# A change to a kernel

A Trainium2 kernel in Tile. Each change is traced through the code before it is run; then its result is given, and at the end why.

## The inputs

From the reference program:

~~~python
D_MODEL = 1024
BATCH = 1
SEQ = 1024
DEPTH = 1
DEC_BATCH = 8
DEC_SEQ = 8
PAST_LEN = 2048
PAGE_SIZE = 128
N_HEADS_SB = 8
HEAD_DIM = 64
D_SB = N_HEADS_SB * HEAD_DIM
D_CONV = D_MODEL - D_SB
D_IN = 3 * D_SB + 2 * D_CONV
CONV_W = 31
FFN_CONV_W = 3
D_FF = 2816
Q_BLOCK = 128
LN_EPS = 1e-5
ALPHA = (2.0 * DEPTH) ** 0.25
BETA_INIT = (8.0 * DEPTH) ** -0.25
SB_BIAS_HI = -1.0
SB_BIAS_LO = -8.0
kernel_name = 'stickbreak_conformer_hybrid_step'
_first_inputs = setup_inputs
_narrow_inputs = setup_inputs
~~~

The reference program's inputs, by name, type and shape:

~~~text
x_prompt: float32 [1, 1024, 1024]
x_sample: float32 [8, 8, 1024]
cache_k: float32 [1, 160, 128, 8, 64]
cache_v: float32 [1, 160, 128, 8, 64]
state_conv: float32 [1, 8, 30, 512]
state_ffn: float32 [1, 8, 2, 2816]
page_table: int32 [8, 16]
c_prompt: float32 [1, 1024]
c_sample: float32 [8, 1024]
w_ada: float32 [1, 1024, 6144]
b_ada: float32 [1, 6144]
w_in: float32 [1, 1024, 2560]
sb_bias: float32 [1, 8]
w_dw: float32 [1, 31, 512]
b_dw: float32 [1, 512]
cln_g: float32 [1, 512]
cln_b: float32 [1, 512]
gn_sb: float32 [1, 512]
gn_conv: float32 [1, 512]
w_out: float32 [1, 1024, 1024]
ln1_g: float32 [1, 1024]
ln1_b: float32 [1, 1024]
w_up: float32 [1, 1024, 5632]
w_fdw: float32 [1, 3, 2816]
b_fdw: float32 [1, 2816]
w_down: float32 [1, 2816, 1024]
ln2_g: float32 [1, 1024]
ln2_b: float32 [1, 1024]
~~~

## The kernel

This version passes the check below. Parts that the changes do not touch are left out, as marked.

~~~python
from contextlib import ExitStack
import numpy as np
import concourse.bass as bass
import concourse.tile as tile
from concourse import mybir
F32 = mybir.dt.float32
F32R = mybir.dt.float32r
BF = mybir.dt.bfloat16
I32 = mybir.dt.int32
AF = mybir.ActivationFunctionType
OP = mybir.AluOpType
PSUM = bass.MemoryType.PSUM
DRAM = bass.MemoryType.DRAM
D = 1024
TP = 1024
TS = 64
T = TP + TS
KT = 8
NFF = 22
ALPHA = 2.0 ** 0.25
EPS = 1e-5
CH = ((0, 384), (384, 768), (768, T))
CHA = ((0, 378), (378, 756), (756, T))
NPG = 16
# ... lines 25 to 30 stand in the diff
               ("maskq", 128), ("colmask", 128), ("rowhi", 1), ("rowlo", 1), ("masks", 512)):
    CST[_n] = (_at, _at + _w)
    _at += _w
NCST = _at
VEC = {}
_at = 0
for _n, _w in (("bada", 32), ("b_dw", 4), ("cln_g", 4), ("cln_b", 4), ("gn_conv", 4), ("gn_sb", 4),
               ("ln1_g", 8), ("ln1_b", 8), ("b_fdw", 22), ("w_fdw", 66), ("w_dw", 124), ("sbk", 8),
               ("sbs", 1), ("s9", 9)):
    VEC[_n] = (_at, _at + _w)
    _at += _w
NVEC = _at
def shape_constants():
    c = np.zeros((128, NCST), np.float32)
    r = np.arange(128)
    def put(n, a):
        c[:a.shape[0], CST[n][0]:CST[n][1]] = a
    put("ident", np.eye(128))
    put("negtri", np.where(r[:, None] == 0, 1.0, -1.0 * (r[:, None] >= r[None, :])))
    put("ntri", -1.0 * (r[:, None] >= r[None, :]))
    put("blk64", (r[:, None] // 64 == r[None, :] // 64) / 64.0)
    put("o512", np.full((128, 128), 1.0 / 512))
# ... lines 53 to 63 left out
def body(nc, tc, d):
    V, A, G, PE, SY = nc.vector, nc.scalar, nc.gpsimd, nc.tensor, nc.sync
    class Open:
        def __init__(self, **kw):
            kw.setdefault("bufs", 1)
            kw.setdefault("reuse_waits", "tile")
            self.cm = tc.tile_pool(**kw)
            self.p = self.cm.__enter__()
        def tile(self, shape, dt, name, bufs=None, tag=None):
            return self.p.tile(shape, dt, name=name, tag=tag or name, **({"bufs": bufs} if bufs else {}))
        def close(self):
            self.cm.__exit__(None, None, None)
    per = Open(name="per")
    rawp = Open(name="rawp")
    drp = Open(name="drp", space=DRAM)
    catp = Open(name="catp", side="right")
    cvp = Open(name="cvp", side="right")
    upp = Open(name="upp", side="right")
    csp = Open(name="csp")
    wsp = Open(name="wsp")
    hpool = Open(name="hpool")
    stp = Open(name="stp")
    def raw(shape):
        return rawp.tile(shape, F32, "raw", bufs=3)
    vec = per.tile([128, NVEC], F32, "vec")
    SY.dma_start(vec, d["vec"])
    def vc(n, i=0, j=None, k=1):
        a = VEC[n][0] + i
        return vec[:, a:a + (k if j is None else j - i)]
    cst = csp.tile([128, NCST], F32, "cst")
    cs = csp.tile([128, KT, 32], F32, "cs")
    cin = csp.tile([128, KT, 9], F32, "cin")
    SY.dma_start(cin, d["cT"])
    def ck(n):
        return cst[:, CST[n][0]:CST[n][1]]
    epsc = per.tile([128, 1], F32, "epsc")
    V.memset(epsc, EPS)
    V.memset(cs, 0.0)
    A.activation(cs[:, :, 0:9], cin, AF.Sigmoid)
    V.tensor_mul(cs[:, :, 0:9], cs[:, :, 0:9], cin)
    mod = per.tile([128, 4, KT, 9], F32, "mod")
    ident = per.tile([128, 128], F32, "ident")
    qscr = drp.tile([4, 128, T], F32, "qscr")
# ... lines 107 to 113 stand in the diff
    HL = hpool.tile([128, KT, T], F32R, "HL")
    catt = catp.tile([128, 4, T], F32, "catt")
    ring = [0]
    XB = 4
    xdma = []
    def ada_unit(st, j):
        P = psA.tile([128, 256], F32, "pa", bufs=1)
        r = []
        for half in range(2):
            t = catt[:, ring[0] % 4, 0:1024].rearrange("p (k c) -> p k c", k=4)
            ring[0] += 1
            with ExitStack() as es:
                if st:
                    es.enter_context(tc.issue_after(xdma[-1]))
                SY.dma_start(t, d["w_ada"][st * 8 + j, half])
            r.append(t)
        for kk in range(4):
            for half in range(2):
                PE.matmul(P[32 * kk:32 * kk + 32, :], cs[:, half * 4 + kk, :], r[half][:, kk, :],
                          start=half == 0, stop=half == 1)
        ps = stp.tile([128, 256], F32, "ps", bufs=2)
        V.tensor_copy(ps, P)
        if st < 2:
            Q = psA.tile([128, 2, 16], F32, "pb", bufs=1)
            for v in range(2):
                PE.matmul(Q[:, v, 0:9], ps[:, 128 * v:128 * v + 128], vc("s9", 0, 9), start=True, stop=True)
            for v in range(2):
                b = vc("bada", (2 * st + v) * 8 + j)
                if v == 0:
                    V.tensor_scalar(mod[:, 2 * st, j, :], Q[:, 0, 0:9], b, None, op0=OP.add)
                else:
                    V.tensor_scalar(mod[:, 2 * st + 1, j, :], Q[:, 1, 0:9], b, 1.0, op0=OP.add, op1=OP.add)
        else:
            Q = psA.tile([128, 256], F32, "pb", bufs=1)
            PE.matmul(Q[0:9, :], vc("s9", 0, 9), ps, start=True, stop=True)
            br = stp.tile([9, 2, 128], F32, "br", bufs=2)
            SY.dma_start(br, d["bg"][:, 128 * j:128 * j + 128].unsqueeze(0).to_broadcast([9, 2, 128]))
            V.scalar_tensor_tensor(br, Q[0:9, :].rearrange("p (v c) -> p v c", v=2), 1.0, br, op0=OP.add, op1=OP.add)
            G.dma_start(gscr[:, :, 128 * j:128 * j + 128], br)
    def split(x, hi, lo):
        A.activation(hi, x, AF.Copy)
        V.tensor_sub(lo, x, hi)
    def make_h(j):
        x = stp.tile([128, T], F32, "xT", bufs=XB)
        xdma.append(SY.dma_start(x, d["xT"][:, j, :]).ins)
        V.tensor_scalar(x[:, 0:TP], x[:, 0:TP], mod[:, 1, j, 0:1], mod[:, 0, j, 0:1], op0=OP.mult, op1=OP.add)
        xs = x[:, TP:T].rearrange("p (b t) -> p b t", t=8)
        V.tensor_tensor(xs, xs, mod[:, 1, j, 1:9].unsqueeze(2).to_broadcast([128, 8, 8]), op=OP.mult)
        V.tensor_tensor(xs, xs, mod[:, 0, j, 1:9].unsqueeze(2).to_broadcast([128, 8, 8]), op=OP.add)
        split(x, HH[:, j, :], HL[:, j, :])
    def wsplit(src, pool, bufs, after=None):
        r = raw([128, 1024])
        with ExitStack() as es:
            if after is not None:
                es.enter_context(tc.issue_after(after))
            SY.dma_start(r, src)
        h = pool.tile([128, 1024], F32R, "whi", bufs=bufs)
        l = pool.tile([128, 1024], F32R, "wlo", bufs=bufs)
        split(r, h, l)
        return h, l
    def mm_kt(ps, w, kt, XH, XL, CH, chunks=(0, 1, 2)):
        h, l = w
        for wt, xt, first, last in ((h, XH, True, False), (h, XL, False, False), (l, XH, False, True)):
            for c in chunks:
                a, b = CH[c]
                PE.matmul(ps[:, c, 0:b - a], wt[:, 128 * kt:128 * kt + 128], xt[:, kt, a:b],
                          start=first and kt == 0, stop=last and kt == KT - 1)
    def win_load(m):
        return wsplit(d["w_in"][m], wsp, 2, xdma[-1] if len(xdma) == KT else None)
# ... lines 183 to 186 left out
    def glu(c, pg, pa):
        sg = stp.tile([128, T], F32, "st", bufs=3)
        up = upp.tile([128, 30 + TP], F32, f"up{c}")
        us = upp.tile([128, 8, 38], F32, f"us{c}")
        with tc.issue_after(xdma[-1]):
            SY.dma_start(us[:, :, 0:30], d["sconv"][:, c])
        V.memset(up[:, 0:30], 0.0)
        for i, (a, b) in enumerate(CHA):
            A.activation(sg[:, a:b], pg[:, i, 0:b - a], AF.Sigmoid)
        for i, (a, b) in enumerate(CHA):
            e = min(b, TP)
            V.tensor_mul(up[:, 30 + a:30 + e], pa[:, i, 0:e - a], sg[:, a:e])
        a = CHA[2][0]
        V.tensor_mul(us[:, :, 30:38], pa[:, 2, TP - a:T - a].rearrange("p (b t) -> p b t", t=8),
                     sg[:, TP:T].rearrange("p (b t) -> p b t", t=8))
        ups.append(up)
        uss.append(us)
        G.dma_start(d["conv_p"][:, c, :], up[:, TP:TP + 30])
        G.dma_start(d["conv_s"][:, c], us[:, :, 8:38])
    convq = []
    def conv(c):
        up, us = ups[c], uss[c]
        op = cv[:, c, 0:TP]
        os = cv[:, c, TP:T].rearrange("p (b t) -> p b t", t=8)
        for k in range(31):
            convq.append((c, k, up, us, op, os))
    def conv_some(n):
        for _ in range(min(n, len(convq))):
            c, k, up, us, op, os = convq.pop(0)
            w = vc("w_dw", c * 31 + k)
            if k == 0:
                V.tensor_scalar(op, up[:, 0:TP], w, vc("b_dw", c), op0=OP.mult, op1=OP.add)
                G.tensor_scalar(os, us[:, :, 0:8], w, vc("b_dw", c), op0=OP.mult, op1=OP.add)
            else:
                V.scalar_tensor_tensor(op, up[:, k:k + TP], w, op, op0=OP.mult, op1=OP.add)
                t = stp.tile([128, 8, 8], F32, "ct", bufs=2)
                G.tensor_scalar(t, us[:, :, k:k + 8], w, None, op0=OP.mult)
                G.tensor_tensor(os, os, t, op=OP.add)
    def proj_out(ps, dst, scale):
        st = stp.tile([128, T], F32, "st", bufs=3)
        for i, (a, b) in enumerate(CHA):
            A.activation(st[:, a:b], ps[:, i, 0:b - a], AF.Copy, scale=scale)
        G.dma_start(dst, st)
        return st
    def v_natural(p, st):
        vb = stp.tile([128, 9, 128], F32, "vb", bufs=1)
        V.memset(vb[:, :, 0], 0.0)
        V.tensor_copy(vb[:, 0:8, 1:127], st[:, 0:1008].rearrange("p (b k) -> p b k", k=BK))
        V.tensor_copy(vb[:, 8, 1:17], st[:, 1008:TP])
        vn = stp.tile([128, 9, 128], F32, "vnA", bufs=1)
        for g0 in range(0, 9, 4):
# ... lines 238 to 240 left out
            for i in range(n):
                PE.transpose(t[0:rk, i, :], vb[:, g0 + i, 0:rk], ident)
            A.activation(vn[0:rk, g0:g0 + n, :], t[0:rk, 0:n, :], AF.Copy)
        G.dma_start(vscr[p, 0:127, 0:8], vn[0:127, 0:8])
        G.dma_start(vscr[p, 0:17, 8], vn[0:17, 8])
    w0, w1 = None, None
    p0, p1 = pso(), pso()
    for j in range(KT):
# ... lines 249 to 254 left out
        mm_kt(p0, w0, j, HH, HL, CHA)
        mm_kt(p1, w1, j, HH, HL, CHA)
    with tc.issue_after(xdma[-1]):
        SY.dma_start(cst, d["cst"])
    V.tensor_copy(ident, ck("ident"))
    glu(0, p0, p1)
    conv(0)
    adaq = [(1, j) for j in range(KT)] + [(2, j) for j in range(KT)]
    def mtile(m):
        w = win_load(m)
        p = pso()
        for kt in range(KT):
            mm_kt(p, w, kt, HH, HL, CHA)
# ... lines 268 to 271 left out
    for c in range(1, 4):
        pg = mtile(16 + c)
# ... lines 274 to 288 left out
    V.tensor_copy(identb, ck("ident"))
# ... lines 290 to 303 left out
    for i in range(2):
# ... lines 305 to 313 left out
        QS.append(bp.tile([128, 2, QC], F32R, f"QS{i}"))
        QL.append(bp.tile([128, 2, QC], F32R, f"QL{i}"))
    LB, ZB = 6, 4
    def scr(shape, name="sc"):
        return psB.tile(shape, F32, name, bufs=2, tag="scr")
    NLE = "natural_log_exp_and_others"
    pre = [tc.keep_in_program_order(A.preload_act_table_set(NLE)).ins]
    def act(out, in_, f, **kw):
        with tc.issue_after(pre[0]):
            A.activation(out, in_, f, **kw)
    def lnexp(out, in_):
        act(out, in_, AF.Ln, bias=epsc)
        act(out, out, AF.Exp, scale=-0.5)
# ... lines 327 to 333 left out
    def prep_pair(p):
# ... lines 335 to 342 left out
        for e in range(2):
            R = slice(64 * e, 64 * e + 64)
# ... lines 345 to 354 left out
    accs = psB.tile([128, 2, QC], F32, "acc", bufs=1)
    def prompt_steps(chunks, acc):
        for p in range(4):
# ... lines 358 to 360 left out
            for qc in chunks:
                q0, q1 = QC * qc, QC * qc + QC
                qs, ql = QS[qc // 2 % 2 ^ qc % 2], QL[qc // 2 % 2 ^ qc % 2]
                for e in range(2):
                    R = slice(64 * e, 64 * e + 64)
# ... lines 366 to 405 left out
                if (p, qc // 2) not in outs:
                    outs[p, qc // 2] = bp.tile([128, 2, QC], F32, "o", bufs=2)
                    last = False
                else:
                    last = True
# ... lines 411 to 426 left out
    for e in range(2):
        R = slice(64 * e, 64 * e + 64)
        for hp in range(4):
            for s in range(2):
                src = sq_[R, 0, hp, :].rearrange("p (q s t) -> p q s t", s=2, t=8)[:, :, s, :]
                dst = qbd[R].rearrange("p (q s) h c -> p q s h c", s=2)[:, :, s, hp, 16 * s + 8 * e:16 * s + 8 * e + 8]
# ... lines 433 to 438 left out
    osT = bp.tile([128, 4, TS], F32, "osT")
    def softplus(dst, src, tmp):
        A.activation(tmp, src, AF.Abs)
        act(tmp, tmp, AF.Exp, scale=-1.0)
        act(tmp, tmp, AF.Ln, bias=1.0)
        V.scalar_tensor_tensor(dst, src, 0.0, tmp, op0=OP.max, op1=OP.add)
    anew = bp.tile([64, 512], F32, "anew")
    spn = bp.tile([64, 512], F32, "spn")
    sn = bp.tile([128, 4, TS], F32, "sn")
    zn = bp.tile([64, 512], F32, "zn")
    tm = bp.tile([64, 512], F32, "tmn")
    t = scr([128, 4, TS])
    for sp in range(4):
        for s in range(2):
            for hp in range(4):
                PE.matmul(t[32 * hp:32 * hp + 32, sp, :], qbd[:, 2 * sp + s, hp, :], sq_[:, 1, hp, :],
                          start=s == 0, stop=s == 1, skip_group_check=True)
    A.activation(sn, t, AF.Identity, bias=vc("sbs"))
    t = scr([128, 512])
    for sp in range(4):
        PE.transpose(t[0:64, 128 * sp:128 * sp + 128], sn[:, sp, :], ck("ident"))
# ... lines 460 to 462 left out
    PE.matmul(t[0:64, :], ck("ntri")[0:64, 0:64], spn, start=True, stop=True)
    V.tensor_add(zn, zn, t[0:64, :])
    act(anew, zn, AF.Exp)
    page_dma = []
    def load_pages(seq, u):
        t = bp.tile([128, 2, 1024], F32, "kv", bufs=5)
        for j in range(2):
            i = seq * NPG + 2 * u + j
            with ExitStack() as st:
                if len(page_dma) >= 4:
                    st.enter_context(tc.issue_after(page_dma[-4].ins))
                pg = SY.value_load(ptab[0:1, i:i + 1], min_val=0, max_val=npool - 1)
            page_dma.append(SY.dma_start(t[:, j, :], d["kv"][bass.ds(pg, 1)].rearrange("o p c -> (o p) c")))
        return t
    def sample_steps():
        for sp in range(4):
            av = psB.tile([128, 2, 128], F32, "av", bufs=1)
            for s in range(2):
                for hp in range(4):
                    PE.matmul(av[32 * hp:32 * hp + 32, s, :], anew[:, 128 * sp + 32 * hp:128 * sp + 32 * hp + 32],
                              vnew[:, 128 * hp:128 * hp + 128], start=s == 0, stop=False, skip_group_check=True)
            lac = None
            for u in range(NPG // 2 - 1, -1, -1):
                kv = [load_pages(2 * sp + s, u) for s in range(2)]
                t = scr([128, 2, 256])
                for s in range(2):
                    for hp in range(4):
                        PE.matmul(t[32 * hp:32 * hp + 32, 0, :], qbd[:, 2 * sp + s, hp, :],
                                  kv[s][:, :, 128 * hp:128 * hp + 128], start=s == 0, stop=s == 1)
                sc = bp.tile([128, 256], F32, "ssc", bufs=2)
                A.activation(sc, t[:, 0, :], AF.Identity, bias=vc("sbs"))
                for j in range(2):
                    PE.matmul(t[:, 1, 128 * j:128 * j + 128], sc[:, 128 * j:128 * j + 128], ck("ident"),
                              start=j == 0, stop=False, skip_group_check=True)
# ... lines 497 to 500 left out
                if lac is None:
                    G.memset(la[64:128, 128:256], 0.0)
                    V.tensor_copy(la[0:64, 128:256], spn[:, 128 * sp:128 * sp + 128])
                else:
                    G.tensor_tensor(la[:, 128:256], lac[0][:, 0:128], lac[1][:, 0:128], op=OP.add)
                V.tensor_add(la[:, 0:128], la[:, 128:256], spt[:, 128:256])
                lac = (la, spt)
                PE.matmul(t[:, 1, :], ck("ntri"), spt, start=False, stop=False, skip_group_check=True)
                PE.matmul(t[:, 1, :], ck("nones"), la, start=False, stop=True, skip_group_check=True)
                ar = bp.tile([128, 256], F32, "sar", bufs=2)
                act(ar, t[:, 1, :], AF.Exp)
                for j in range(2):
                    for s in range(2):
                        for hp in range(4):
                            PE.matmul(av[32 * hp:32 * hp + 32, s, :],
                                      ar[:, 128 * j + 32 * hp:128 * j + 32 * hp + 32],
                                      kv[s][:, j, 512 + 128 * hp:512 + 128 * hp + 128],
                                      start=False, stop=u == 0 and j == 1, skip_group_check=True)
                yield
# ... lines 520 to 522 left out
            for s in range(2):
                PE.transpose(t[:, s, :], ob[:, s, :], ck("ident"))
            for s in range(2):
                for e in range(2):
                    R = slice(64 * e, 64 * e + 64)
                    src = t[R, s, :].rearrange("p (h s e t) -> p h s e t", h=4, s=2, e=2)[:, :, s, e, :]
                    V.tensor_copy(osT[R, :, 8 * (2 * sp + s):8 * (2 * sp + s) + 8], src)
    def conv_norm():
        for (a, b) in CHA:
            n = b - a
            m = psB.tile([128, 512], F32, "z", bufs=ZB)
            for c in range(4):
                PE.matmul(m[:, 0:n], ck("o512"), cv[:, c, a:b], start=c == 0, stop=c == 3)
            for c in range(4):
                V.tensor_sub(cv[:, c, a:b], cv[:, c, a:b], m[:, 0:n])
            yield
            m = psB.tile([128, 512], F32, "z", bufs=ZB)
            for c in range(4):
                q = bp.tile([128, 512], F32, "cq", bufs=LB, tag="l")
                A.activation(q[:, 0:n], cv[:, c, a:b], AF.Square)
                PE.matmul(m[:, 0:n], ck("o512"), q[:, 0:n], start=c == 0, stop=c == 3)
            yield
# ... lines 545 to 548 left out
            yield
        sil = []
        with tc.high_priority():
            for c in range(4):
                sil.append(A.activation(cv[:, c, :], cv[:, c, :], AF.Silu, bias=vc("cln_b", c), scale=vc("cln_g", c)))
            with tc.issue_after(sil[-1].ins):
                pre[0] = A.preload_act_table_set(NLE).ins
        yield
        for (a, b) in CHA:
            n = b - a
            m = psB.tile([128, 512], F32, "z", bufs=ZB)
            for c in range(4):
                q = bp.tile([128, 512], F32, "cq", bufs=LB, tag="l")
                A.activation(q[:, 0:n], cv[:, c, a:b], AF.Square)
                PE.matmul(m[:, 0:n], ck("o512"), q[:, 0:n], start=c == 0, stop=c == 3)
            yield
            r = bp.tile([128, 512], F32, "cr", bufs=LB, tag="l")
            lnexp(r[:, 0:n], m[:, 0:n])
            for c in range(4):
                V.scalar_tensor_tensor(cv[:, c, a:b], cv[:, c, a:b], vc("gn_conv", c), r[:, 0:n],
                                       op0=OP.mult, op1=OP.mult)
            G.dma_start(cscr[:, :, a:b], cv[:, :, a:b])
            yield
    pa_, pb_ = prompt_steps((3, 0), accs[:, 0]), prompt_steps((2, 1), accs[:, 1])
    ss_, cn_ = sample_steps(), conv_norm()
    done = object()
    live, i = True, 0
    while live:
        live = False
        for g, k in ((ss_, 1), (pa_, 1), (pb_, 1)):
            for _ in range(k):
                if next(g, done) is not done:
                    live = True
        conv_some(3)
        i += 1
        if not convq and i > 14:
            for _ in range(3):
                if next(cn_, done) is not done:
                    live = True
    def gain_s(dst, src, r):
        for p in range(4):
            V.scalar_tensor_tensor(catt[:, p, TP:T], osT[:, p, :], vc("gn_sb", p), r[:, 64 * p:64 * p + 64],
                                   op0=OP.mult, op1=OP.mult)
# ... lines 592 to 606 stand in the diff
    V.tensor_tensor(mB, mod[:, 3], vc("ln1_b", 0, 8).unsqueeze(2).to_broadcast([128, KT, 9]), op=OP.mult)
    V.tensor_add(mB, mB, mod[:, 2])
    def row_stats(pool, y, n):
        st = pool.tile([128, 2, 6], F32, "bst", bufs=2)
        for c in range(2):
            V.bn_stats(st[0:n, c, :], y[0:n, 512 * c:512 * c + 512])
        mv = pool.tile([128, 2], F32, "bmv", bufs=2)
        V.bn_aggr(mv[0:n], st[0:n])
        w = pool.tile([128, 4], F32, "bw", bufs=2)
        v = w[0:n, 0:1]
        V.tensor_scalar(v, mv[0:n, 1:2], EPS, None, op0=OP.add)
        act(w[0:n, 1:2], v, AF.Ln)
        act(w[0:n, 2:3], w[0:n, 1:2], AF.Exp, scale=-0.5)
        r = w[0:n, 2:3]
        V.tensor_tensor(w[0:n, 1:2], r, r, op=OP.mult)
        V.tensor_tensor(w[0:n, 1:2], w[0:n, 1:2], v, op=OP.mult)
# ... lines 623 to 630 stand in the diff
        SY.dma_start(cc[:, :, 0:n], cscr[:, :, t0:t0 + n])
        x = raw([128, D])
        SY.dma_start(x[0:n], d["xn"][t0:t0 + n, :])
        ch_ = cp.tile([128, KT, 128], F32R, "ch", bufs=2)
        cl_ = cp.tile([128, KT, 128], F32R, "cl", bufs=2)
        split(catt[:, :, t0:t0 + n], ch_[:, 0:4, 0:n], cl_[:, 0:4, 0:n])
        split(cc[:, :, 0:n], ch_[:, 4:8, 0:n], cl_[:, 4:8, 0:n])
        po = psC.tile([128, 2, 512], F32, "pm", bufs=2)
        for kt in range(KT):
            wh, wl = WO[kt]
            for xt, wt, first, last in ((ch_, wh, 1, 0), (ch_, wl, 0, 0), (cl_, wh, 0, 1)):
# ... lines 642 to 899 stand in the diff
    "ffn_p": (128, NFF, 2), "ffn_s": (128, NFF, 8, 2),
}
def lay_out(i):
    n = {k: np.asarray(v) for k, v in i.items()}
    a = {}
    x = np.concatenate([n["x_prompt"].reshape(TP, D), n["x_sample"].reshape(TS, D)], 0)
    a["xn"] = x
    a["xT"] = x.T.reshape(KT, 128, T).transpose(1, 0, 2)
    c = np.concatenate([n["c_prompt"], n["c_sample"]], 0)
    a["cT"] = c.T.reshape(KT, 128, 9).transpose(1, 0, 2)
    w = n["w_ada"][0].reshape(2, 4, 128, 6, 8, 128)
    pairs = []
    for u, v in ((0, 1), (3, 4), (2, 5)):
        p = w[:, :, :, [u, v]]
        pairs.append(p.transpose(4, 0, 2, 1, 3, 5).reshape(8, 2, 128, 4, 256))
    a["w_ada"] = np.concatenate(pairs, 0)
    ba = n["b_ada"][0].reshape(6, D)
    a["bg"] = ba[[2, 5]]
    a["w_in"] = n["w_in"][0].reshape(KT, 128, 20, 128).transpose(2, 1, 0, 3).reshape(20, 128, 1024)
    a["w_out"] = n["w_out"][0].reshape(KT, 128, D)
    a["w_up"] = n["w_up"][0].reshape(KT, 128, 44, 128).transpose(2, 1, 0, 3).reshape(44, 128, 1024)
    a["w_down"] = n["w_down"][0].reshape(NFF, 128, D)
    ck = n["cache_k"][0]
    npool = ck.shape[0]
    kt = ck.reshape(npool, 128, 4, 128).transpose(0, 3, 2, 1).reshape(npool, 128, 512)
    a["kv"] = np.concatenate([kt, n["cache_v"][0].reshape(npool, 128, 512)], 2)
    a["ptab"] = n["page_table"].reshape(1, -1)
    a["sconv"] = n["state_conv"][0].transpose(2, 0, 1).reshape(4, 128, 8, 30).transpose(1, 0, 2, 3)
    a["sffn"] = n["state_ffn"][0].transpose(2, 0, 1).reshape(NFF, 128, 8, 2).transpose(1, 0, 2, 3)
# ... lines 929 to 932 left out
    for name, k in (("b_dw", 4), ("cln_g", 4), ("cln_b", 4), ("gn_conv", 4), ("gn_sb", 4), ("ln1_g", 8),
                    ("ln1_b", 8), ("b_fdw", NFF)):
        put(name, n[name][0].reshape(k, 128).T)
    put("w_fdw", n["w_fdw"][0].reshape(3, NFF, 128).transpose(2, 1, 0).reshape(128, 66))
# ... lines 937 to 943 left out
    a["lnr"] = np.stack([n["ln1_g"][0], n["ln1_b"][0], n["ln2_g"][0], n["ln2_b"][0]])
    return {k: np.ascontiguousarray(x) for k, x in a.items()}
def kernel(**inputs):
# ... lines 947 to 960 left out
    cp = np.asarray(r["conv_p"]).transpose(2, 1, 0).reshape(1, 1, 30, 512)
    cs = np.asarray(r["conv_s"]).transpose(2, 3, 1, 0).reshape(1, 8, 30, 512)
    fp = np.asarray(r["ffn_p"]).transpose(2, 1, 0).reshape(1, 1, 2, NFF * 128)
    fs = np.asarray(r["ffn_s"]).transpose(2, 3, 1, 0).reshape(1, 8, 2, NFF * 128)
    out = (
        y[:TP].reshape(1, TP, D), y[TP:].reshape(8, 8, D),
        kT[:, :TP].T.reshape(1, 1, TP, 8, 64), vT[:, :TP].T.reshape(1, 1, TP, 8, 64), cp, fp,
        kT[:, TP:].T.reshape(1, 8, 8, 8, 64), vT[:, TP:].T.reshape(1, 8, 8, 8, 64), cs, fs,
    )
    return tuple(np.ascontiguousarray(o) for o in out)
~~~

## The check

Each version is built for the chip and then run in the instruction-level simulator with its race detector on. The run must end, and the outputs must be finite and agree with the reference within bounds. A version can fail by a data race, a semaphore race, a deadlock, NaN or inf, wrong values, a read of memory that it has not written, or a refusal by the build. The simulator fills memory that was never written with NaN and refuses most reads of bytes that still belong to an earlier tile. Tile gives a tile its slot at its first write; tiles of one tag take their slots in the order in which the code first writes them, while other ready work may be reordered; a deadlock over slots is found when the kernel is built. The race detector takes semaphore waits and drains, with what follows from them, as order. Queue order serves between TensorE's matmuls and transposes, except in the row-tile case below; on another engine it does not order a compute instruction's write after an earlier compute instruction's read, whatever the distance. It also counts as data races, when nothing orders them, two engines on one PSUM bank and 32-partition quadrant, reads included; two matmuls from different row tiles of one tiling mode into one bank and quadrant; and two Pool instructions in which different Q7 cores both read or both write the same 16 partitions, the cores being counted from each operand's start partition. A wait on an engine's compute instruction covers its earlier compute instructions. Most reads of SBUF or PSUM bytes last written under another tensor's name are refused, padding included.

## Change 1, to the kernel above

~~~diff
--- before.py
+++ after.py
@@ -25,6 +25,9 @@
 QC = 256
 BK = 126
 NEG = -1e30
+NB = 272
+NR = 9
+GROUPS = ((0, 8), (8, 15), (15, NFF))
 CST = {}
 _at = 0
 for _n, _w in (("ident", 128), ("negtri", 128), ("ntri", 128), ("blk64", 128), ("o512", 128), ("nones", 128),
@@ -107,7 +110,7 @@
     vscr = drp.tile([4, 127, 9, 128], F32, "vscr")
     gscr = drp.tile([9, 2, D], F32, "gscr")
     cscr = drp.tile([128, 4, T], F32, "cscr")
-    x1scr = drp.tile([T, D], F32, "x1scr")
+    fscr = drp.tile([128, 9, NFF, 128], F32, "fscr")
     xscr = drp.tile([T, D], F32, "xscr")
     psA = Open(name="psA", space=PSUM)
     HH = hpool.tile([128, KT, T], F32R, "HH")
@@ -592,15 +595,17 @@
     rms(None, osT.rearrange("p a b -> p (a b)"), 256, gain_s)
     for p in (psB, bp, csp, cvp):
         p.close()
-    h2p = Open(name="h2p")
+    h2x = Open(name="h2x")
     wop = Open(name="wop")
     cp = Open(name="cp", side="right")
     psC = Open(name="psC", space=PSUM)
-    HH = h2p.tile([128, KT, T], F32R, "H2H")
-    HL = h2p.tile([128, KT, T], F32R, "H2L")
     WO = [wsplit(d["w_out"][kt], wop, 8) for kt in range(KT)]
+    XH, XL = [None, None], [None, None]
+    XH[0] = h2x.tile([128, 7, 4, NB], F32R, "XH0")
+    XL[0] = h2x.tile([128, 7, 4, NB], F32R, "XL0")
     g1p = cp.tile([128, D], F32, "g1p")
-    SY.dma_start(g1p, gscr[0:1, 0, :].to_broadcast([128, D]))
+    for b in range(8):
+        SY.dma_start(g1p[8 * b:8 * b + 8], gscr[b + 1:b + 2, 0, :].to_broadcast([8, D]))
     mA = per.tile([128, KT, 9], F32, "mA")
     mB = per.tile([128, KT, 9], F32, "mB")
     V.tensor_tensor(mA, mod[:, 3], vc("ln1_g", 0, 8).unsqueeze(2).to_broadcast([128, KT, 9]), op=OP.mult)
@@ -623,8 +628,42 @@
         V.tensor_scalar(w[0:n, 1:2], w[0:n, 1:2], -0.5, 1.5, op0=OP.mult, op1=OP.add)
         V.tensor_tensor(w[0:n, 3:4], w[0:n, 1:2], r, op=OP.mult)
         return mv[0:n, 0:1], w[0:n, 3:4]
-    xh = []
-    for tt in range(9):
+    def combine(o):
+        def sub(i, j, k):
+            G.tensor_tensor(o[:, i], o[:, j], o[:, k], op=OP.subtract)
+        sub(2, 7, 0)
+        sub(4, 5, 7)
+        sub(1, 5, 2)
+        sub(6, 3, 1)
+    def operands_pair(g, q, ya, yb):
+        for kt in range(4):
+            pt = psC.tile([128, 4, 128], F32, "pt", bufs=3)
+            for i, (y, k) in enumerate(((ya, kt), (yb, kt), (ya, kt + 4), (yb, kt + 4))):
+                PE.transpose(pt[:, i, :], y[:, 128 * k:128 * k + 128], ident)
+            o = cp.tile([128, 8, 128], F32, "ot", bufs=2)
+            for k, dst, src in ((kt, o[:, 0:8:7], pt[:, 0:2]), (kt + 4, o[:, 3:6:2], pt[:, 2:4])):
+                A.activation(dst, src, AF.Identity, bias=mB[:, k, 0:1], scale=mA[:, k, 0:1])
+            combine(o)
+            c = slice(128 * q, 128 * q + 128)
+            split(o[:, 0:7], XH[g][:, :, kt, c], XL[g][:, :, kt, c])
+    def operands_sample(y):
+        pt = psC.tile([128, KT, TS], F32, "pt", bufs=3)
+        for k in range(KT):
+            PE.transpose(pt[:, k, :], y[0:TS, 128 * k:128 * k + 128], ident[0:TS, 0:TS])
+        hs = cp.tile([128, KT, 8, 8], F32, "hs")
+        V.tensor_tensor(hs, pt.rearrange("p k (b t) -> p k b t", t=8),
+                        mA[:, :, 1:9].unsqueeze(3).to_broadcast([128, KT, 8, 8]), op=OP.mult)
+        o = cp.tile([128, 8, 4, 32], F32, "os")
+        for i, (k, h) in ((0, (0, 0)), (7, (0, 1)), (3, (4, 0)), (5, (4, 1))):
+            V.tensor_tensor(o[:, i].rearrange("p k (b t) -> p k b t", t=8), hs[:, k:k + 4, 4 * h:4 * h + 4],
+                            mB[:, k:k + 4, 1 + 4 * h:5 + 4 * h].unsqueeze(3).to_broadcast([128, 4, 4, 8]), op=OP.add)
+        combine(o)
+        return o
+    def sample_split(g):
+        for i in range(7):
+            split(osm[:, i, :, 16 * g:16 * g + 16], XH[g][:, i, :, 256:NB], XL[g][:, i, :, 256:NB])
+    ys = {}
+    for tt in (8, 0, 4, 1, 5, 2, 6, 3, 7):
         t0 = 128 * tt
         n = min(128, T - t0)
         cc = cp.tile([128, 4, 128], F32, "cc", bufs=2)
@@ -642,258 +681,201 @@
                 for c in range(2):
                     PE.matmul(po[0:n, c, :], xt[:, kt, 0:n], wt[:, 512 * c:512 * c + 512],
                               start=bool(first and kt == 0), stop=bool(last and kt == KT - 1))
-        if tt == 8:
-            for b in range(8):
-                SY.dma_start(g1p[8 * b:8 * b + 8], gscr[b + 1:b + 2, 0, :].to_broadcast([8, D]))
         y = cp.tile([128, D], F32, "y", bufs=4)
         V.tensor_mul(y[0:n], po[0:n].rearrange("p a b -> p (a b)"), g1p[0:n])
+        if tt == 8:
+            SY.dma_start(g1p, gscr[0:1, 0, :].to_broadcast([128, D]))
         V.scalar_tensor_tensor(y[0:n], x[0:n], ALPHA, y[0:n], op0=OP.mult, op1=OP.add)
         mu, rs = row_stats(cp, y, n)
         V.tensor_scalar(y[0:n], y[0:n], mu, rs, op0=OP.subtract, op1=OP.mult)
         G.dma_start(xscr[t0:t0 + n, :], y[0:n])
-        xh.append((y, n))
-        if tt % 3 == 2:
-            c = tt // 3
-            a, b = CH[c]
-            w = b - a
-            for kt in range(KT):
-                pt = psC.tile([128, 512], F32, "pt", bufs=3)
-                for i, (yy, m) in enumerate(xh):
-                    PE.transpose(pt[:, 128 * i:128 * i + m], yy[0:m, 128 * kt:128 * kt + 128], ident[0:m, 0:m])
-                hf = cp.tile([128, 384], F32, "hf", bufs=2)
-                e = min(b, TP) - a
-                V.tensor_scalar(hf[:, 0:e], pt[:, 0:e], mA[:, kt, 0:1], mB[:, kt, 0:1], op0=OP.mult, op1=OP.add)
-                if e < w:
-                    hs = hf[:, e:w].rearrange("p (b t) -> p b t", t=8)
-                    V.tensor_tensor(hs, pt[:, e:w].rearrange("p (b t) -> p b t", t=8),
-                                    mA[:, kt, 1:9].unsqueeze(2).to_broadcast([128, 8, 8]), op=OP.mult)
-                    V.tensor_tensor(hs, hs, mB[:, kt, 1:9].unsqueeze(2).to_broadcast([128, 8, 8]), op=OP.add)
-                split(hf[:, 0:w], HH[:, kt, a:b], HL[:, kt, a:b])
-            xh = []
-    for p in (psC, cp, wop, catp):
+        ys[tt] = y
+        if tt == 8:
+            osm = operands_sample(y)
+            sample_split(0)
+        elif tt in (4, 5):
+            operands_pair(0, tt - 4, ys[tt - 4], ys[tt])
+    wop.close()
+    h2y = Open(name="h2y")
+    XH[1] = h2y.tile([128, 7, 4, NB], F32R, "XH1")
+    XL[1] = h2y.tile([128, 7, 4, NB], F32R, "XL1")
+    sample_split(1)
+    for q in range(2):
+        operands_pair(1, q, ys[2 + q], ys[6 + q])
+    for p in (psC, cp, catp):
         p.close()
-    dwp = Open(name="dwp")
+    dwp = Open(name="dwp", side="right")
     dp = Open(name="dp", side="right")
     psD = Open(name="psD", space=PSUM)
-    acc = [dp.tile([128, D], F32, f"acc{i}") for i in range(9)]
     sft = dp.tile([128, NFF, 8, 2], F32, "sft")
     SY.dma_start(sft, d["sffn"])
     fop = dp.tile([128, NFF, 2], F32, "fop")
     fos = dp.tile([128, NFF, 8, 2], F32, "fos")
-    def up_w(m):
-        return wsplit(d["w_up"][m], dwp, 4)
-    def up_ps():
-        return psD.tile([128, 3, 512], F32, "pu", bufs=2)
-    def up_mm(p, w, chunks):
-        for kt in range(KT):
-            mm_kt(p, w, kt, HH, HL, CH, chunks)
-    def up_tile(m):
-        w, p = up_w(m), up_ps()
-        up_mm(p, w, (0, 1, 2))
-        return p
-    def gate(f, pg):
+    def half_split(src):
+        h = dwp.tile([128, 512], F32R, "whi", bufs=NR)
+        l = dwp.tile([128, 512], F32R, "wlo", bufs=NR)
+        split(src, h, l)
+        return h, l
+    def up_weights(f):
+        rg, rv = raw([128, 1024]), raw([128, 1024])
+        SY.dma_start(rg, d["w_up"][NFF + f])
+        SY.dma_start(rv, d["w_up"][f])
+        a11, a12, a21, a22 = rg[:, 0:512], rg[:, 512:1024], rv[:, 0:512], rv[:, 512:1024]
+        s1 = dp.tile([128, 512], F32, "s1", bufs=1)
+        W = [half_split(a11)]
+        G.tensor_tensor(s1, a21, a22, op=OP.add)
+        G.tensor_tensor(a21, a11, a21, op=OP.subtract)
+        G.tensor_tensor(a11, s1, a11, op=OP.subtract)
+        W.append(half_split(a11))
+        W.append(half_split(s1))
+        W.append(half_split(a12))
+        G.tensor_tensor(a12, a12, a11, op=OP.subtract)
+        W.append(half_split(a21))
+        W.append(half_split(a12))
+        W.append(half_split(a22))
+        return W
+    def product(acc, W, i, gs_, start):
+        h, l = W[i]
+        for kt in range(4):
+            for wt, xt, p in ((h, XH, 0), (h, XL, 1), (l, XH, 2)):
+                for g in gs_:
+                    PE.matmul(acc[g][:, 0:NB], wt[:, 128 * kt:128 * kt + 128], xt[g][:, i, kt, :],
+                              start=start and kt == 0 and p == 0, stop=kt == 3 and p == 2, skip_group_check=True)
+    def bank():
+        return psD.tile([128, 512], F32, "pu", bufs=8)
+    def up(f, W, gss):
         gp = dp.tile([128, 2 + TP], F32, "gp", bufs=1)
         gs = dp.tile([128, 8, 10], F32, "gs", bufs=1)
+        vt = dp.tile([128, 2, 2, NB], F32, "vt", bufs=2)
+        u2 = dp.tile([128, 2, NB], F32, "u2", bufs=1)
         V.memset(gp[:, 0:2], 0.0)
         V.tensor_copy(gs[:, :, 0:2], sft[:, f])
-        for i, (a, b) in enumerate(CH):
-            e = min(b, TP)
-            A.activation(gp[:, 2 + a:2 + e], pg[:, i, 0:e - a], AF.Copy)
-        a = CH[2][0]
-        A.activation(gs[:, :, 2:10], pg[:, 2, TP - a:T - a].rearrange("p (b t) -> p b t", t=8), AF.Copy)
+        def gate_out(fn, g, h):
+            s = 4 * h + 2 * g
+            fn(gp[:, 2 + 128 * s:2 + 128 * s + 256], slice(0, 256), lambda a: a)
+            fn(gs[:, s:s + 2, 2:10], slice(256, NB), lambda a: a.rearrange("p (b t) -> p b t", t=8))
+        for gg in gss:
+            PA, PB, PC = ({g: bank() for g in gg} for _ in range(3))
+            product(PA, W, 0, gg, True)
+            for g in gg:
+                A.activation(vt[:, 0, g], PA[g][:, 0:NB], AF.Copy)
+            product(PB, W, 1, gg, True)
+            for g in gg:
+                V.tensor_add(u2[:, g], vt[:, 0, g], PB[g][:, 0:NB])
+            product(PC, W, 2, gg, True)
+            for g in gg:
+                V.tensor_add(vt[:, 1, g], vt[:, 0, g], PC[g][:, 0:NB])
+            product(PA, W, 3, gg, False)
+            for g in gg:
+                gate_out(lambda o, c, v: A.activation(o, v(PA[g][:, c]), AF.Copy), g, 0)
+            product(PB, W, 4, gg, False)
+            for g in gg:
+                V.tensor_add(vt[:, 1, g], vt[:, 1, g], PB[g][:, 0:NB])
+            product(PC, W, 5, gg, False)
+            for g in gg:
+                gate_out(lambda o, c, v: V.tensor_add(o, v(u2[:, g, c]), v(PC[g][:, c])), g, 1)
+            product(PB, W, 6, gg, False)
+            for g in gg:
+                V.tensor_add(vt[:, 0, g], vt[:, 0, g], PB[g][:, 0:NB])
         V.tensor_copy(fop[:, f], gp[:, TP:TP + 2])
         V.tensor_copy(fos[:, f], gs[:, :, 8:10])
-        c = dp.tile([128, T], F32, "gc", bufs=2)
-        cp_, cs_ = c[:, 0:TP], c[:, TP:T].rearrange("p (b t) -> p b t", t=8)
+        c = dp.tile([128, 4, NB], F32, "gc", bufs=1)
+        cp_, cs_ = c[:, :, 0:256], c[:, :, 256:NB].rearrange("p a (b t) -> p a b t", t=8)
         for k in range(3):
             w = vc("w_fdw", f * 3 + k)
+            gpk = gp[:, k:k + TP].rearrange("p (a i) -> p a i", a=4)
+            gsk = gs[:, :, k:k + 8].rearrange("p (a b) t -> p a b t", a=4)
             if k == 0:
-                V.tensor_scalar(cp_, gp[:, 0:TP], w, vc("b_fdw", f), op0=OP.mult, op1=OP.add)
-                V.tensor_scalar(cs_, gs[:, :, 0:8], w, vc("b_fdw", f), op0=OP.mult, op1=OP.add)
+                V.tensor_scalar(cp_, gpk, w, vc("b_fdw", f), op0=OP.mult, op1=OP.add)
+                V.tensor_scalar(cs_, gsk, w, vc("b_fdw", f), op0=OP.mult, op1=OP.add)
             else:
-                V.scalar_tensor_tensor(cp_, gp[:, k:k + TP], w, cp_, op0=OP.mult, op1=OP.add)
-                V.scalar_tensor_tensor(cs_, gs[:, :, k:k + 8], w, cs_, op0=OP.mult, op1=OP.add)
-        gelu[0] = A.activation(c, c, AF.Gelu).ins
-        return c
-    def val(c, pv, last):
-        fh = dp.tile([128, T], F32R, "fh", bufs=2)
-        fl = dp.tile([128, T], F32R, "fl", bufs=2)
-        for i, (a, b) in reversed(list(enumerate(CH))):
-            V.tensor_mul(c[:, a:b], c[:, a:b], pv[:, i, 0:b - a])
-            if last:
-                split(c[:, a:b], fh[:, a:b], fl[:, a:b])
-        if not last:
-            split(c, fh, fl)
-        return fh, fl
-    rows, g2 = {}, {}
-    def load_rows():
-        rows[0] = dp.tile([128, 2, D], F32, "rows", bufs=1)
-        SY.dma_start(rows[0], d["lnr"][0:2].unsqueeze(0).to_broadcast([128, 2, D]))
-        A.activation(rows[0], rows[0], AF.Copy, scale=ALPHA)
-        g2["p"] = dp.tile([128, D], F32, "g2p", bufs=1)
-        SY.dma_start(g2["p"], gscr[0:1, 1, :].to_broadcast([128, D]))
-        g2["s"] = dp.tile([64, D], F32, "g2s", bufs=1)
-        for b in range(8):
-            SY.dma_start(g2["s"][8 * b:8 * b + 8], gscr[b + 1:b + 2, 1, :].to_broadcast([8, D]))
-    def residual(i):
-        t0, c = 128 * (i // 2), i % 2
-        n = min(128, T - t0)
-        cs_ = slice(512 * c, 512 * c + 512)
-        x = dp.tile([128, 512], F32, "fx", bufs=2)
-        G.dma_start(x[0:n], xscr[t0:t0 + n, cs_])
-        G.tensor_tensor(x[0:n], x[0:n], rows[0][0:n, 0, cs_], op=OP.mult)
-        G.tensor_tensor(x[0:n], x[0:n], rows[0][0:n, 1, cs_], op=OP.add)
-        G.dma_start(x1scr[t0:t0 + n, cs_], x[0:n])
-    def fold_residual():
+                V.scalar_tensor_tensor(cp_, gpk, w, cp_, op0=OP.mult, op1=OP.add)
+                V.scalar_tensor_tensor(cs_, gsk, w, cs_, op0=OP.mult, op1=OP.add)
+        gelu = A.activation(c, c, AF.Gelu).ins
+        v4 = vt.rearrange("p h g i -> p (h g) i")
+        G.tensor_tensor(v4, v4, c, op=OP.mult)
+        SY.dma_start(fscr[:, 0:8, f, :].rearrange("p (a q) i -> p a q i", a=4),
+                     v4[:, :, 0:256].rearrange("p a (q i) -> p a q i", q=2))
+        SY.dma_start(fscr[:, 8, f, 0:TS].rearrange("p (a i) -> p a i", a=4), v4[:, :, 256:NB])
+        return gelu
+    for f in range(NFF):
+        gelu = up(f, up_weights(f), ((0,), (1,)) if f in (0, NFF - 1) else ((0, 1),))
+    G.dma_start(d["ffn_p"], fop)
+    G.dma_start(d["ffn_s"], fos)
+    with tc.issue_after(gelu):
+        pre[0] = A.preload_act_table_set(NLE).ins
+    for p in (h2y, h2x, psD, dp, dwp):
+        p.close()
+    wdp = Open(name="wdp")
+    ep = Open(name="ep", side="right")
+    psE = Open(name="psE", space=PSUM)
+    acc = [ep.tile([128, D], F32, f"acc{i}") for i in range(9)]
+    rows = [ep.tile([128, 2, D], F32, f"rows{i}") for i in range(2)]
+    g2p = ep.tile([128, D], F32, "g2p")
+    g2s = ep.tile([64, D], F32, "g2s")
+    for i in range(2):
+        SY.dma_start(rows[i], d["lnr"][2 * i:2 * i + 2].unsqueeze(0).to_broadcast([128, 2, D]))
+    A.activation(rows[0], rows[0], AF.Copy, scale=ALPHA)
+    SY.dma_start(g2p, gscr[0:1, 1, :].to_broadcast([128, D]))
+    for b in range(8):
+        SY.dma_start(g2s[8 * b:8 * b + 8], gscr[b + 1:b + 2, 1, :].to_broadcast([8, D]))
+    def finish(tt, pd, t0, n, g2):
+        w = ep.tile([128, 8], F32, "fw", bufs=3)
+        a = acc[tt]
+        for c in range(2):
+            cs_ = slice(512 * c, 512 * c + 512)
+            z = ep.tile([128, 512], F32, "fz", bufs=2)
+            V.tensor_mul(z[0:n], pd[0:n, c, :], g2[0:n, cs_])
+            V.scalar_tensor_tensor(a[0:n, cs_], z[0:n], 1.0, a[0:n, cs_], op0=OP.mult, op1=OP.add,
+                                   accum_out=w[0:n, c:c + 1])
+        mu, v, r, q = (w[0:n, i:i + 1] for i in range(2, 6))
+        y = ep.tile([128, D], F32, "fy", bufs=2)
+        V.tensor_scalar(mu, w[0:n, 0:1], w[0:n, 1:2], -1.0 / D, op0=OP.add, op1=OP.mult)
+        A.activation(y[0:n], a[0:n], AF.Square, bias=mu, accum_out=v)
+        act(r, v, AF.Ln, scale=1.0 / D, bias=epsc[0:n])
+        act(r, r, AF.Exp, scale=-0.5)
+        V.scalar_tensor_tensor(y[0:n], a[0:n], mu, rows[1][0:n, 0, :], op0=OP.add, op1=OP.mult)
+        V.tensor_scalar(q, v, 1.0 / D, EPS, op0=OP.mult, op1=OP.add)
+        V.scalar_tensor_tensor(q, r, r, q, op0=OP.mult, op1=OP.mult)
+        V.tensor_scalar(q, q, -0.5, 1.5, op0=OP.mult, op1=OP.add)
+        V.tensor_tensor(r, q, r, op=OP.mult)
+        for c in range(2):
+            h = slice(512 * c, 512 * c + 512)
+            V.scalar_tensor_tensor(y[0:n, h], y[0:n, h], r, rows[1][0:n, 1, h], op0=OP.mult, op1=OP.add)
+            SY.dma_start(d["y"][t0:t0 + n, h], y[0:n, h])
+    ws = [wsplit(d["w_down"][f], wdp, 13) for f in range(NFF)]
+    for grp, (f0, f1) in enumerate(GROUPS):
+        nf = f1 - f0
         for tt in range(9):
             t0 = 128 * tt
             n = min(128, T - t0)
-            V.tensor_mul(acc[tt][0:n], acc[tt][0:n], g2["p" if tt < 8 else "s"][0:n])
-            for c in range(2):
-                cs_ = slice(512 * c, 512 * c + 512)
-                x = dp.tile([128, 512], F32, "fx", bufs=2)
-                SY.dma_start(x[0:n], x1scr[t0:t0 + n, cs_])
-                V.tensor_add(acc[tt][0:n, cs_], acc[tt][0:n, cs_], x[0:n])
-        rows[1] = dp.tile([128, 2, D], F32, "rows", bufs=1)
-        SY.dma_start(rows[1], d["lnr"][2:4].unsqueeze(0).to_broadcast([128, 2, D]))
-    def down_mm(tt, fs, ws, pd=None):
-        t0 = 128 * tt
-        n = min(128, T - t0)
-        if pd is None:
-            pd = [psD.tile([128, 512], F32, "pd", bufs=2) for _ in range(2)]
-        k = len(fs)
-        for i, ((fh, fl), (wh, wl)) in enumerate(zip(fs, ws)):
-            for xt, wt, first, last in ((fh, wh, 1, 0), (fh, wl, 0, 0), (fl, wh, 0, 1)):
-                for c in range(2):
-                    PE.matmul(pd[c][0:n, :], xt[:, t0:t0 + n], wt[:, 512 * c:512 * c + 512],
-                              start=bool(first and i == 0), stop=bool(last and i == k - 1))
-        return pd, t0, n
-    def down(ph, fs, ws):
-        for tt in range(9):
-            pd, t0, n = down_mm(tt, fs, ws)
-            for c in range(2):
-                cs_ = slice(512 * c, 512 * c + 512)
-                o = acc[tt][0:n, cs_]
-                if ph == 0:
-                    V.tensor_copy(o, pd[c][0:n, :])
-                elif ph < FOLD:
-                    V.tensor_add(o, o, pd[c][0:n, :])
-                else:
-                    t = dp.tile([128, 512], F32, "dt", bufs=2, tag="fx")
-                    V.tensor_mul(t[0:n], pd[c][0:n, :], g2["p" if tt < 8 else "s"][0:n, cs_])
-                    V.tensor_add(o, o, t[0:n])
-        if ph == FOLD - 1:
-            fold_residual()
-    ep = Open(name="ep")
-    def final(fs, wp, ws):
-        junk = dp.tile([128, 2 + TP], F32, "gp", bufs=1)
-        order = (8, 6, 7, 0, 1, 2, 3, 4, 5)
-        pds = []
-        for i, tt in enumerate(order):
-            pd = None
-            if i % 3 != 2:
-                pu = up_ps()
-                pd = [pu[:, 0], pu[:, 1]]
-            pds.append(down_mm(tt, fs, wp if tt < 8 else ws, pd))
-        st = {}
-        def first(i, between):
-            tt = order[i]
-            pd, t0, n = pds[i]
-            w = dp.tile([128, 8], F32, "fw", bufs=9)
-            for c in range(2):
-                cs_ = slice(512 * c, 512 * c + 512)
-                o, p = acc[tt][0:n, cs_], pd[c][0:n, :]
-                if tt == 8:
-                    t = dp.tile([128, 512], F32, "dt", bufs=2, tag="fx")
-                    V.tensor_mul(t[0:n], p, g2["s"][0:n, cs_])
-                    p = t[0:n]
-                V.scalar_tensor_tensor(o, p, 1.0, o, op0=OP.mult, op1=OP.add, accum_out=w[0:n, c:c + 1])
-                next(between, None)
-            mu, v, r = w[0:n, 2:3], w[0:n, 3:4], w[0:n, 4:5]
-            V.tensor_scalar(mu, w[0:n, 0:1], w[0:n, 1:2], -1.0 / D, op0=OP.add, op1=OP.mult)
-            A.activation(junk[0:n, 0:D], acc[tt][0:n], AF.Square, bias=mu, accum_out=v)
-            act(r, v, AF.Ln, scale=1.0 / D, bias=epsc[0:n])
-            act(r, r, AF.Exp, scale=-0.5)
-            st[i] = w, n, t0
-        def second(i):
-            w, n, t0 = st[i]
-            z = raw([128, D])
-            mu, v, q = w[0:n, 2:3], w[0:n, 3:4], w[0:n, 5:6]
-            V.scalar_tensor_tensor(z[0:n], acc[order[i]][0:n], mu, rows[1][0:n, 0, :], op0=OP.add, op1=OP.mult)
-            V.tensor_scalar(q, v, 1.0 / D, EPS, op0=OP.mult, op1=OP.add)
-            st[i] = w, n, t0, z
-        def third(i):
-            w, n, t0, z = st[i]
-            r, q = w[0:n, 4:5], w[0:n, 5:6]
-            V.scalar_tensor_tensor(q, r, r, q, op0=OP.mult, op1=OP.mult)
-            yield
-            V.tensor_scalar(q, q, -0.5, 1.5, op0=OP.mult, op1=OP.add)
-            yield
-            V.tensor_tensor(r, q, r, op=OP.mult)
-            if i < 7:
-                y = acc[order[i]]
-                A.activation(y[0:n], z[0:n], AF.Copy, scale=r)
-                G.tensor_tensor(y[0:n], y[0:n], rows[1][0:n, 1, :], op=OP.add)
-                SY.dma_start(d["y"][t0:t0 + n, :], y[0:n])
+            g2 = g2p if tt < 8 else g2s
+            fr = raw([128, 8, 128])[:, 0:nf, 0:n]
+            SY.dma_start(fr, fscr[:, tt, f0:f1, 0:n])
+            fh = ep.tile([128, 8, 128], F32R, "fh", bufs=2)
+            fl = ep.tile([128, 8, 128], F32R, "fl", bufs=2)
+            split(fr, fh[:, 0:nf, 0:n], fl[:, 0:nf, 0:n])
+            pd = psE.tile([128, 2, 512], F32, "pd", bufs=4)
+            for i in range(nf):
+                wh, wl = ws[f0 + i]
+                for xt, wt, first, last in ((fh, wh, 1, 0), (fh, wl, 0, 0), (fl, wh, 0, 1)):
+                    for c in range(2):
+                        PE.matmul(pd[0:n, c, :], xt[:, i, 0:n], wt[:, 512 * c:512 * c + 512],
+                                  start=bool(first and i == 0), stop=bool(last and i == nf - 1))
+            a, p = acc[tt][0:n], pd[0:n].rearrange("p a b -> p (a b)")
+            if grp == 0:
+                V.tensor_copy(a, p)
+            elif grp == 1:
+                V.tensor_add(a, a, p)
+                x = ep.tile([128, D], F32, "fx", bufs=2)
+                SY.dma_start(x[0:n], xscr[t0:t0 + n, :])
+                G.tensor_tensor(x[0:n], x[0:n], rows[0][0:n, 0], op=OP.mult)
+                G.tensor_tensor(x[0:n], x[0:n], rows[0][0:n, 1], op=OP.add)
+                V.tensor_mul(a, a, g2[0:n])
+                V.tensor_add(a, a, x[0:n])
             else:
-                for c in range(2):
-                    h = slice(512 * c, 512 * c + 512)
-                    V.scalar_tensor_tensor(z[0:n, h], z[0:n, h], r, rows[1][0:n, 1, h], op0=OP.mult, op1=OP.add)
-                    SY.dma_start(d["y"][t0:t0 + n, h], z[0:n, h])
-        with tc.manual_schedule():
-            for i in range(10):
-                g = third(i - 1) if i else iter(())
-                if i < 9:
-                    first(i, g)
-                for _ in g:
-                    pass
-                if i < 9:
-                    second(i)
-    FOLD = 8
-    NPH = NFF // 2
-    pend = None
-    gelu = [None]
-    for ph in range(NPH):
-        fs, ws = [], []
-        for i in range(2):
-            f = 2 * ph + i
-            if f == 0:
-                wg, wv, pg, pv = up_w(NFF), up_w(0), up_ps(), up_ps()
-                for ch in ((0, 1), (2,)):
-                    up_mm(pg, wg, ch)
-                    up_mm(pv, wv, ch)
-                c = gate(f, pg)
-            else:
-                c = gate(f, up_tile(NFF + f))
-                if i == 0:
-                    down(*pend)
-                pv = up_tile(f)
-            fs.append(val(c, pv, f == NFF - 1))
-            if ph < NPH - 1:
-                ws.append(wsplit(d["w_down"][f], dwp, 4))
-        pend = (ph, fs, ws)
-        if ph == 0:
-            load_rows()
-        elif ph < 7:
-            for i in range(3):
-                residual(3 * ph - 3 + i)
-    G.dma_start(d["ffn_p"], fop)
-    G.dma_start(d["ffn_s"], fos)
-    with tc.issue_after(gelu[0]):
-        pre[0] = A.preload_act_table_set(NLE).ins
-    wp, ws = [], []
-    for f in (NFF - 2, NFF - 1):
-        r = raw([128, D])
-        SY.dma_start(r, d["w_down"][f])
-        r2 = raw([128, D])
-        G.tensor_tensor(r2, r, g2["p"], op=OP.mult)
-        for scaled, r in ((False, r), (True, r2)):
-            h = dwp.tile([128, D], F32R, "whi", bufs=4)
-            l = dwp.tile([128, D], F32R, "wlo", bufs=4)
-            split(r, h, l)
-            (wp if scaled else ws).append((h, l))
-    final(fs, wp, ws)
-    for p in (ep, dwp, h2p, psD, dp, drp, rawp, per):
+                finish(tt, pd, t0, n, g2)
+    for p in (psE, ep, wdp, drp, rawp, per):
         p.close()
 OUTS = {
     "y": (T, D), "kT": (4, 128, T), "vT": (4, 128, T), "conv_p": (128, 4, 30), "conv_s": (128, 4, 8, 30),
~~~

### Trace

1. Hunks in order.
 - Constants `NB`, `NR` and `GROUPS`.
 - DRAM `x1scr` becomes `fscr` [128, 9, 22, 128].
 - `h2p` becomes `h2x` with `XH0`/`XL0` [128, 7, 4, 272]. `g1p` now takes the sample rows first.
 - `combine`, `operands_pair`, `operands_sample` and `sample_split` are new, and the tile order is 8, 0, 4, 1, 5, 2, 6, 3, 7.
 - `wop` closes early and `h2y` opens.
 - The up projection becomes seven half-size products in 8 `pu` banks, with `whi`/`wlo` rings of 9.
 - The down projection becomes its own phase: `wdp` (13 slots), tag `raw` (3 slots), `pd` (4 × 2 banks), `finish`.

2. Is the seven-product algebra right?
 - Activations: slots 0, 7, 3, 5 hold b11, b12, b21, b22. `combine` makes o2 = b12−b11, o4 = b22−b12, o1 = b22−o2, o6 = b21−o1.
 - Weights: W0 = a11, W1 = a21+a22−a11, W2 = a21+a22, W3 = a12, W4 = a11−a21, W5 = a12−W1, W6 = a22. Here `a21` is overwritten while `a11` is still the original, as W4 needs.
 - PA ends as P0+P3 = c11. `u2`+PC = P0+P1+P2+P5 = c12. `vt[:,0]` = P0+P1+P4+P6 = c21. `vt[:,1]` = P0+P2+P1+P4 = c22.
 - All four match the block product.

3. Do the columns land on the right tokens? With `s = 4 * h + 2 * g`, g=0 covers tiles 0, 1 and 4, 5, and g=1 covers 2, 3 and 6, 7. This matches `operands_pair(0, tt - 4, ...)` and `ys[2 + q], ys[6 + q]`. The sample columns 16g..16g+16 of half h are sequences 4h+2g and the next. In `v4`, a = 2h+g, so 256a = 128s, and the `fscr` writes agree.

4. PSUM accumulation. `start` is true only on the first matmul of products 0, 1, 2 in each bank. Products 3 to 6 add with start=False onto banks whose bits are set. The Trainium skill's PSUM page allows a synchronised mid-group read, and Tile orders the pair by bank. Each PA, PB or PC tile owns one bank, so no other group's first matmul clears its bits. Six live tiles fit 8 slots, and they are first written in creation order. `psC` takes 4 + 3 = 7 banks and `psE` takes 8.

5. Unwritten bytes. `XH`/`XL` columns 0:256 come from the pairs and 256:272 from `sample_split`, for all 7 slots and 4 kt. `gp` gets 2 + 4·256 columns. `fscr[:, 8]` is read at `0:n` = 0:64, which was written. `osm` lives in `cp`, still open at `sample_split(1)`. `y` holds tiles 2, 6, 3, 7 in its 4 slots. No hole here.

6. Pool operands. `combine`, the weight sums and `v4 * c` all start at partition 0 in SBUF, so each core keeps its own 16 partitions and no PSUM is touched. The `g1p` reload for tile 0 follows tile 8's read, and Tile tracks that reuse.

7. Up-phase rings. Each f uses 7 `whi` of 9. The next f's third piece waits for W0 of this f, which waits on nothing later. `raw`: f takes two of three slots, and the next `rv` waits for this f's `rg`, freed by the W0–W5 work. When f=0 runs ((0,),(1,)), W0..W6 stay live for both passes, and 7 ≤ 9. No cycle.

8. Space, in bytes per partition.
 - Output phase: `h2x` 60928, `wop` 65536, `catp` 17408, raw 12288, printed `per` about 3488. `cp` is 4096+4096+16384+16384+8192+2048+4096+224 = 55520. The total is about 215168.
 - The old phase by the same count is about 212608.
 - Down phase: `wdp` 106496, `ep` 98400, raw 12288, `per` 3488, in all 220672.
 - The Trainium skill's SBUF page gives 229376 active and about 212992 after the 16 KiB scratch. Both new totals lie between the two figures. The lines that create the core are left out, so the reserve in force is not shown. A refusal for space stays possible.

9. Down-phase rings. The code writes `ws = [wsplit(d["w_down"][f], wdp, 13) for f in range(NFF)]` before the loop. Inside the loop stands `fr = raw([128, 8, 128])[:, 0:nf, 0:n]`. `wsplit` also begins with `r = raw([128, 1024])`. So tag `raw` has the order w0..w21, then fr for group 0, tt=0. Can the 22 weight loads finish before any down matmul?
 - f=0: raw slot 0, split into whi/wlo slot 0.
 - f=12: split into slot 12, and the ring of 13 is full.
 - f=13, 14, 15: the DMAs fill the three raw slots. The split of f=13 needs a whi slot, and the first to come free is that of `ws[0]`.
 - f=16: its raw slot needs f=13's raw to be released, so it waits on that split.
 - Last, f=21: it waits on earlier ones the same way.

10. What frees `ws[0]`? Its last readers are the group 0 matmuls at tt=8, with f0..f1 = 0..8. Even tt=0 of group 0 needs `fh`/`fl`, split from `fr`. `fr` shares tag `raw` and is first written after w21. Tiles of one tag are first written in code order, so `fr` cannot overtake w16..w21. Hence `fr` waits on w16's raw, w16 on the split of w13, that split on `ws[0]`'s release, and that release on `fr`.

11. Could another release break the loop? The three raw slots hold w13, w14, w15, all blocked on whi/wlo. No other reader exists for those tiles. The first 13 weights are read only by matmuls that need an `fr`. Reordering other ready work does not help, because nothing in the chain is ready. The cycle holds on every schedule.

12. `finish`, briefly. `w` columns 0, 1 are written by `accum_out` before use, and `mu` is minus the mean. `q` is the Newton step 1.5−0.5·r²·(v/D+EPS). `fy` is written by Square and then overwritten for the result. The values are sound.

13. Weighing. The certain fault is the slot cycle between `raw` (3) and `whi`/`wlo` (13), with 22 weights queued ahead of the first `fr`. It should be found as a deadlock when the kernel is built. A space refusal is the second possibility, since it depends on a reserve not printed. The algebra, layout and PSUM use look right. The forecast is a deadlock.

Verdict before the run: it deadlocks (chance of passing: 5 in 100).

### Result

The version was refused by the build.

~~~text
ValueError: Not enough space for pool "cp" with 54.25 kb per partition, max_allocated=0 in MemoryType.SB. There was 51.9375 kb per partition left
  Pool allocated at kernel.py:74
  line 938, in kernel: body(nc, tc, d)
  line 879, in body: p.close()
  line 78, in close: self.cm.__exit__(None, None, None)
~~~

## Trying a fix

Pool `cp` wants 54.25 kb, 55552 bytes; 51.9375 kb, 53184 bytes, is left. Step 8 left this open. Beside `h2x` and `wop`, `g1p`, `cc`, `ch`, `cl`, `y`, `ot`, `hs`, `os` and padded statistics make up the sum; `ot` has two buffers. One buffer saves 4096 of the 2368 bytes missing; `y` needs four. Adding back `h2x`, `wop` and `catp` leaves 197056 bytes for the down phase, where `ep` (98400) and 13 weight slots (106496) need 204896. Twelve slots make it 196704. Steps 9 to 11 also hold: 22 loads precede the first `fr`. Each group's weights must load just before its `fr` tiles; slot reuse then follows earlier last uses.

~~~diff
--- before.py
+++ after.py
@@ -641,5 +641,5 @@
             for i, (y, k) in enumerate(((ya, kt), (yb, kt), (ya, kt + 4), (yb, kt + 4))):
                 PE.transpose(pt[:, i, :], y[:, 128 * k:128 * k + 128], ident)
-            o = cp.tile([128, 8, 128], F32, "ot", bufs=2)
+            o = cp.tile([128, 8, 128], F32, "ot", bufs=1)
             for k, dst, src in ((kt, o[:, 0:8:7], pt[:, 0:2]), (kt + 4, o[:, 3:6:2], pt[:, 2:4])):
                 A.activation(dst, src, AF.Identity, bias=mB[:, k, 0:1], scale=mA[:, k, 0:1])
@@ -844,7 +844,8 @@
             V.scalar_tensor_tensor(y[0:n, h], y[0:n, h], r, rows[1][0:n, 1, h], op0=OP.mult, op1=OP.add)
             SY.dma_start(d["y"][t0:t0 + n, h], y[0:n, h])
-    ws = [wsplit(d["w_down"][f], wdp, 13) for f in range(NFF)]
+    ws = []
     for grp, (f0, f1) in enumerate(GROUPS):
         nf = f1 - f0
+        ws += [wsplit(d["w_down"][f], wdp, 12) for f in range(f0, f1)]
         for tt in range(9):
             t0 = 128 * tt
~~~

`cp` falls to 51456 bytes against 53184, and the down phase fits by 352 bytes. The single `ot` is rewritten only after its split. At most 8 weights serve one group, so 12 slots suffice, and every `raw` or `whi` reuse waits only on earlier code. The narrow 352 bytes and a value or race fault not reached by the refused build are the remaining risks; a pass is likelier than not. Chance of passing: 77 in 100.

The patched version was refused by the build.

~~~text
ValueError: Unable to balance aps with more than 3 dims for APs fscr_101 and vt_8993 with shapes [128, 8, 1, 128] and [128, 4, 2, 128]; aps [[25344, 128], [2816, 8], [1, 1], [1, 128]] and [[1088, 128], [272, 4], [128, 2], [1, 128]]
  Generated at kernel.py:797
  line 938, in kernel: with tile.TileContext(nc, schedule_with_timeline_sim=True) as tc:
~~~

### A second try, on top of the first

The space refusal is gone: the first patch met it, and another fault that it hid now shows. The message names the copy of `v4[:, :, 0:256]` into `fscr[:, 0:8, f, :]`. On the `vt` side, tile halves of 128 columns sit in blocks of stride 272 (`NB`), so a and q cannot merge: partition, 4, 2 and 128 make four dimensions. On the `fscr` side a and q merge to 8 steps of 2816. The balance allows three. A repair must drop one dimension from each copy. One DMA for each q does so, with 4 blocks of 128 on both sides; tile index is 2a+q, hence `q:8:2`. Padding `vt` behind the sample columns could not help, for the sample columns part the blocks. The sample copy, 4 blocks of 16, already has three dimensions.

~~~diff
--- before.py
+++ after.py
@@ -795,6 +795,6 @@
         v4 = vt.rearrange("p h g i -> p (h g) i")
         G.tensor_tensor(v4, v4, c, op=OP.mult)
-        SY.dma_start(fscr[:, 0:8, f, :].rearrange("p (a q) i -> p a q i", a=4),
-                     v4[:, :, 0:256].rearrange("p a (q i) -> p a q i", q=2))
+        for q in range(2):
+            SY.dma_start(fscr[:, q:8:2, f, :], v4[:, :, 128 * q:128 * q + 128])
         SY.dma_start(fscr[:, 8, f, 0:TS].rearrange("p (a i) -> p a i", a=4), v4[:, :, 256:NB])
         return gelu
~~~

Both sides of each copy become 128 by 4 by 128, so no fourth dimension is left, and together the two copies write the same bytes as before. The stepped slice of `fscr` has the form already used on `o`. The extra DMA per `f` takes no tile. The open risk is a later stage of the build, or a race or value fault, that neither refusal let the check reach; the slot order of the first patch should hold. Chance of passing: 77 in 100.

The patched version passed the check.

The run confirms both space cuts and the split copy; the patched version was not run on a chip. The patch cures the refusals. It gives up the second `ot` buffer, one weight slot and the loading of later groups' weights ahead of the first `fr`. In the first try, "saves 4096 of the 2368 bytes missing" is false: 4096 are saved where 2368 are missing. Its "Each group's weights must load just before its `fr` tiles" is stricter than the slots require: with 12 slots, up to 12 weights could be loaded before the first `fr` without the cycle. The regrouped loads were not tested alone.

## Why change 1 failed

Pools that are open together must fit in what SBUF leaves after its reserve. The amount left agrees with the Trainium skill's SBUF page, which takes 16 KiB of descriptor scratch from 224 KiB. Before the change the removed `hf` took 3072 bytes of `cp`, where the new `ot`, `hs` and `os` take 14336, and the old phase came to about 212608.

The second rule comes from the build's own message: a DMA's two access patterns, once brought to the same number of dimensions, may have at most three, the partition included. A contiguous run does not help when the other side's stride forces it to be split. The old code had no such copy: its gated tiles stayed in SBUF and fed the down matmuls directly.

On a chip. The build refuses this version, so no program exists and nothing reaches a chip.

The trace in hindsight. Step 8 formed the sum and then left it open: "the reserve in force is not shown". The SBUF page it cites already subtracts the scratch, giving about 208 KiB. Step 8's own 215168 exceeds that, and with 32-byte rounding the printed tiles come to 215200. Lines left out can only add to it. With that reserve the refusal was therefore certain, and step 13 ranked it second as merely possible.

The down phase was over as well: 220672 by the same count. The patched version's 12 slots take 8192 off, leaving 212480.

Step 3 rightly matched the tiles of the `fscr` writes, but no step counted the dimensions of that copy, which the build refused next.

The slot cycle of steps 9 to 11 follows from the printed lines, but no run showed it, since space stopped the build. The patched version does not have it: it loads 8 weights before the first `fr`, and each later group's weights after the `fr` tiles of the group before.

To carry over. When a change regroups pools, add up every phase's open SBUF pools with each slot rounded up to 32 bytes, and compare with the about 208 KiB left after the 16 KiB descriptor scratch; with that reserve and no `offset=`, a total above that from printed tiles alone is a refusal, whatever tiles the lines left out add. For each new DMA, also count the dimensions that each side needs once the last runs of both are cut alike: more than three on either side is a refusal.
